# A change to a kernel

A Trainium2 kernel in Tile. Each change is traced through the code before it is run; then its result is given, and at the end why.

## The inputs

From the reference program:

~~~python
D_MODEL = 1024
BATCH = 1
SEQ = 128
DEPTH = 2
DEC_BATCH = 1
DEC_SEQ = 1024
PAST_LEN = 256
GRID_W = 64
N_MIXERS = 2
N_POOL_LAYERS = (DEPTH + 1) // 2
N_SSD_LAYERS = DEPTH // 2
POOL_WINDOWS = (2, 4, 8, 16)
POOL_GROUPS = len(POOL_WINDOWS)
POOL_CH = D_MODEL // POOL_GROUPS
D_INNER = 2 * D_MODEL
HEAD_DIM = 64
SSD_HEADS = D_INNER // HEAD_DIM
SSD_GROUPS = 8
HEADS_PER_GROUP = SSD_HEADS // SSD_GROUPS
D_STATE = 128
D_CONV = 4
CHUNK = 128
CONV_CH = D_INNER + 2 * SSD_GROUPS * D_STATE
IN_PROJ_COLS = D_INNER + CONV_CH + 2 * SSD_HEADS
NORM_GROUP = D_INNER // SSD_GROUPS
FFN_HIDDEN = -(-8 * D_MODEL // (3 * 256)) * 256
ALPHA = float((2 * DEPTH) ** 0.25)
BETA = float((8 * DEPTH) ** -0.25)
LN_EPS = 1e-5
RMS_EPS = 1e-5
kernel_name = "hybrid_pool_ssd_diffusion_step"
_drawn_inputs = setup_inputs
def setup_inputs(seed: int = 0) -> dict:
    key = jax.random.key(seed)
    ks = jax.random.split(key, 24)
    f32 = jnp.float32
    nrm = lambda k, shape, s: jax.random.normal(k, shape, f32) * s
    dt0 = jnp.exp(jax.random.uniform(ks[11], (N_SSD_LAYERS, 2, SSD_HEADS), f32, np.log(1e-3), np.log(1e-1)))
    return {
        "x_prompt": nrm(ks[0], (BATCH, SEQ, D_MODEL), 1.0),
        "x_sample": nrm(ks[1], (DEC_BATCH, DEC_SEQ, D_MODEL), 1.0),
        "c": nrm(ks[2], (DEC_BATCH, D_MODEL), 1.0),
        "state_ssm": nrm(ks[3], (DEC_BATCH, N_SSD_LAYERS, 2, SSD_HEADS, HEAD_DIM, D_STATE), 0.5),
        "c_ctx": nrm(ks[4], (D_MODEL,), 1.0),
        "w_ada": nrm(ks[5], (DEPTH, D_MODEL, 6 * D_MODEL), 0.5 * D_MODEL ** -0.5),
        "b_ada": nrm(ks[6], (DEPTH, 6 * D_MODEL), 0.02),
        "w_pool": nrm(ks[7], (N_POOL_LAYERS, POOL_GROUPS, POOL_CH, POOL_CH), BETA * POOL_CH ** -0.5),
        "pool_scale": 1.0 + nrm(ks[8], (N_POOL_LAYERS, D_MODEL), 0.02),
        "ssd_w_in": nrm(ks[9], (N_SSD_LAYERS, D_MODEL, IN_PROJ_COLS), D_MODEL ** -0.5),
        "ssd_conv_w": nrm(ks[10], (N_SSD_LAYERS, D_CONV, CONV_CH), D_CONV ** -0.5),
        "ssd_conv_b": nrm(ks[12], (N_SSD_LAYERS, CONV_CH), 0.02),
        "ssd_dt_bias": dt0 + jnp.log(-jnp.expm1(-dt0)),
        "ssd_a_log": jnp.log(jax.random.uniform(ks[13], (N_SSD_LAYERS, 2, SSD_HEADS), f32, 1.0, 16.0)),
        "ssd_d": 1.0 + nrm(ks[14], (N_SSD_LAYERS, SSD_HEADS), 0.02),
        "ssd_norm_w": 1.0 + nrm(ks[15], (N_SSD_LAYERS, D_INNER), 0.02),
        "ssd_w_out": nrm(ks[16], (N_SSD_LAYERS, D_INNER, D_MODEL), BETA * D_INNER ** -0.5),
        "ffn_w_in": nrm(ks[17], (DEPTH, D_MODEL, 2 * FFN_HIDDEN), D_MODEL ** -0.5),
        "ffn_w_out": nrm(ks[18], (DEPTH, FFN_HIDDEN, D_MODEL), BETA * FFN_HIDDEN ** -0.5),
        "ln1_g": 1.0 + nrm(ks[19], (DEPTH, D_MODEL), 0.02),
        "ln1_b": nrm(ks[20], (DEPTH, D_MODEL), 0.02),
        "ln2_g": 1.0 + nrm(ks[21], (DEPTH, D_MODEL), 0.02),
        "ln2_b": nrm(ks[22], (DEPTH, D_MODEL), 0.02),
    }
def setup_inputs(seed=0):
    import zlib
    import numpy as np
    out = dict(_drawn_inputs(seed))
    spreads = {}
    factors = {}
    for name, (base, spread) in spreads.items():
        noise = np.random.default_rng([zlib.crc32(name.encode()), seed]).standard_normal(out[name].shape)
        drawn = base * np.exp(spread * noise) if base else spread * noise
        out[name] = __import__('jax').numpy.asarray(drawn.astype(out[name].dtype))
    for name, factor in factors.items():
        out[name] = (out[name] * factor).astype(out[name].dtype)
    return out
~~~

## The kernel

This version passes the check below. Parts that the changes do not touch are left out, as marked.

~~~python
import itertools
from contextlib import ExitStack
import numpy as np
import concourse.bass as bass
import concourse.tile as tile
from concourse import mybir
from concourse.masks import make_identity
from concourse._compat import with_exitstack
F16 = mybir.dt.float16
F32 = mybir.dt.float32
I32 = mybir.dt.int32
AF = mybir.ActivationFunctionType
# ... lines 13 to 15 left out
P = 128
DM = 1024
KD = DM // P
TS, TP = 1024, 128
NT = TS + TP
CW = 384
NCH = 3
HID = 2816
KH = HID // P
DI = 2048
NG = 8
ALPHA = float(4.0 ** 0.25)
EPS = 1e-5
GRID_W = 64
WINS = (2, 4, 8, 16)
SW = 256.0
SX = 16.0
INV = 1.0 / (SW * SX)
XW = 1158
PO = 1027
NCHK = 9
# ... lines 37 to 42 stand in the diff
VB = 26
ARENA = VOFF + VB * CW * 4
SEGS = [[(0, 384, 0)], [(0, 384, 0)], [(0, 256, 0), (256, 384, 1)]]
GW = [384, 384, 387]
GSEG = [[(0, 384, 0, 0)], [(0, 384, 0, 0)], [(0, 256, 0, 0), (256, 384, 1, 3)]]
def _tables():
    bands, bandp, inv = [], [], []
    rows = TS // GRID_W
    for g, k in enumerate(WINS):
        left, right = k // 2, k - 1 - k // 2
        rel = np.arange(k + 1)[None, :, None]
# ... lines 54 to 58 left out
        bands.append(ok.reshape(P, -1))
        i, j = np.arange(P)[:, None], np.arange(P)[None, :]
        bandp.append((i >= j - left) & (i <= j + right))
# ... lines 62 to 64 left out
        inv += [1.0 / (SX * cnt(rows)), 1.0 / cnt(GRID_W), 1.0 / (SX * cnt(TP))]
# ... lines 66 to 68 left out
def hybrid_kernel(ctx: ExitStack, tc: tile.TileContext, x_prompt, x_sample, c, state_ssm, c_ctx, w_ada, b_ada, w_pool,
                  pool_scale, ssd_w_in, ssd_conv_w, ssd_conv_b, ssd_dt_bias, ssd_a_log, ssd_d, ssd_norm_w, ssd_w_out,
                  ffn_w_in, ffn_w_out, ln1_g, ln1_b, ln2_g, ln2_b, t_band, t_bandp, t_inv,
                  y_prompt, y_sample, new_state, stop=None, dbg=None):
    nc = tc.nc
    mm = nc.tensor.matmul
    cst = ctx.enter_context(tc.tile_pool(name="cst", bufs=1))
    wp = ctx.enter_context(tc.tile_pool(name="wp", bufs=1))
# ... lines 77 to 81 left out
    def view(off, shape, dt=F32):
        n = int(np.prod(shape)) * (4 if dt == F32 else 2)
        n4 = (n + 3) // 4
        assert off % 4 == 0 and off + n <= ARENA, (off, shape)
        a = arena[:, off // 4:off // 4 + n4]
        if dt != F32:
            a = a.bitcast(dt)
        if len(shape) > 1:
            names = "abcdef"[:len(shape)]
            a = a.rearrange(f"p ({' '.join(names)}) -> p {' '.join(names)}", **dict(zip(names[1:], shape[1:])))
        return a
    class Ring:
        def __init__(self, off, shape, dt, n):
            size = (int(np.prod(shape)) * (4 if dt == F32 else 2) + 3) // 4 * 4
            self.bufs = [view(off + i * size, shape, dt) for i in range(n)]
            self.end = off + n * size
            self.at = 0
        def __call__(self):
            self.at += 1
            return self.bufs[(self.at - 1) % len(self.bufs)]
# ... lines 102 to 105 left out
    def tmp(tag, w=CW):
        return tp.tile([P, w], F32, tag=tag, bufs=TMP[tag], name=nm(tag))
# ... lines 108 to 113 left out
    def release(*tiles):
        for a in tiles:
            vfree.append(vheld.pop(id(a))[1])
    def htile():
        return vtile((2, CW), F16)
    def psum(tag, shape):
        return pp.tile(shape, F32, tag=tag, bufs=3 if tag == "mm" else 1, name=nm(tag))
# ... lines 121 to 172 left out
    def ada(l, v, both=False):
        ps = psum("b2", [P, 512])
        for kp in range(4):
            ws = []
            for b in range(2):
                tag = ("ws", 3) if b == 0 or not both else ("wh", 6)
                w = wp.tile([P, 2, 512], F32, tag=tag[0], bufs=tag[1], name=nm("wa"))
                src = w_ada[l, :, v * DM + b * 512:v * DM + (b + 1) * 512]
                nc.sync.dma_start(w, src.rearrange("(j k p) n -> k p j n", j=2, k=4)[kp])
                ws.append(w)
            for b in range(2):
                for j in range(2):
                    q = 2 * j + b
                    mm(ps[32 * q:32 * q + 32, :], scT[:, j * 4 + kp, :], ws[b][:, j, :], start=kp == 0, stop=kp == 3)
            yield
        ev = wp.tile([P, 512], F32, tag="ws", bufs=3, name=nm("ev"))
        nc.scalar.copy(ev, ps)
        pt = psum("b3", [P, 4, 2, 2, 32])
        for blk in range(4):
            nc.tensor.transpose(pt[:, blk], ev[:, blk * P:(blk + 1) * P], ident)
        for b in range(2):
            out = mod[l][:, v, 4 * b:4 * b + 4, :]
            bias = bada[:, l, v, 4 * b:4 * b + 4].unsqueeze(2).to_broadcast([P, 4, 2])
            nc.vector.tensor_tensor(out=out, in0=pt[:, :, 0, b, 0:2], in1=bias, op=ALU.add)
            nc.vector.tensor_tensor(out=out, in0=pt[:, :, 1, b, 0:2], in1=out, op=ALU.add)
        if v in (1, 4):
            nc.vector.tensor_scalar(out=mod[l][:, v], in0=mod[l][:, v], scalar1=1.0, scalar2=None, op0=ALU.add)
        yield
    def run(gen):
        for _ in gen:
            pass
    def run_some(gen, n):
        for _ in range(n):
            next(gen, None)
    def chain(*gens):
        for g_ in gens:
            yield from g_
    def bc2(col):
        return col.unsqueeze(2).to_broadcast([P, KD, 2])
    def mod_affine(l, s, nl, v):
        a = cst.tile([P, KD, 2], F32, name=nm("ma"))
        b = cst.tile([P, KD, 2], F32, name=nm("mb"))
        nc.vector.tensor_tensor(out=a, in0=mod[nl][:, v + 1], in1=bc2(lng[s][:, l]), op=ALU.mult)
        nc.vector.tensor_scalar(out=a, in0=a, scalar1=SX, scalar2=None, op0=ALU.mult)
        nc.vector.tensor_tensor(out=b, in0=mod[nl][:, v + 1], in1=bc2(lnb[s][:, l]), op=ALU.mult)
        nc.vector.tensor_tensor(out=b, in0=b, in1=mod[nl][:, v], op=ALU.add)
        nc.vector.tensor_scalar(out=b, in0=b, scalar1=SX, scalar2=None, op0=ALU.mult)
        return a, b
    def gate(l, v, mul=None, scale=INV):
        g = cst.tile([P, KD, 2], F32, name=nm("gate"))
        nc.vector.tensor_scalar(out=g, in0=mod[l][:, v], scalar1=scale, scalar2=None, op0=ALU.mult)
# ... lines 224 to 230 stand in the diff
        wh = wp.tile([P, 2, 8, P], F16, tag="wh", bufs=6, name=nm("wh"))
# ... lines 232 to 238 stand in the diff
        for wh, n in whs:
            for i in range(n):
                mm(ps, wh[:, 0, i, :cols], rhs(k, 0), start=k == 0, stop=False)
                mm(ps, wh[:, 0, i, :cols], rhs(k, 1), start=False, stop=False)
                mm(ps, wh[:, 1, i, :cols], rhs(k, 0), start=False, stop=k == nk - 1)
                k += 1
                if k == nk and done:
                    done()
                yield
    def product(ps, whs, rhs, cols=P):
        run(product_steps(ps, whs, rhs, cols))
    def weave(main, ns, filler, nf):
        due = 0.0
        for _ in main:
            due += nf / ns
            while due >= 0.999:
                due -= 1.0
                next(filler, None)
        run(filler)
    def ln_stats_add(st, m, cc, d):
        sd, sq = st["acc"][cc]
        if m == 0:
            st["first"][cc] = d
            nc.scalar.activation(sq, d, AF.Square)
            return
        q = tmp("sq")
        nc.scalar.activation(q, d, AF.Square)
        if m < KD - 1 or cc < NCH - 1:
            nc.gpsimd.tensor_tensor(out=sd, in0=st["first"][cc] if m == 1 else sd, in1=d, op=ALU.add)
            nc.gpsimd.tensor_tensor(out=sq, in0=sq, in1=q, op=ALU.add)
        if m == KD - 1:
            st["ps"][cc] = (psum("b0", [P, CW]), psum("b1", [P, CW]))
            for ps, a, b in zip(st["ps"][cc], (sd, sq), (d, q)):
                mm(ps, onesd, a, start=True, stop=cc < NCH - 1)
                if cc == NCH - 1:
                    mm(ps, onesd, b, start=False, stop=True)
    def new_stats(off):
        acc = [view(off + cc * 2 * CW * 4, [2, CW]) for cc in range(NCH)]
        return {"ps": {}, "acc": [(a[:, 0], a[:, 1]) for a in acc], "first": {}}
    def ln_moments(st, cc):
        p1, p2 = st["ps"][cc]
        mean, var = st["acc"][cc]
        nc.scalar.copy(mean, p1)
        nc.scalar.activation(var, p1, AF.Square)
        nc.vector.tensor_tensor(out=var, in0=p2, in1=var, op=ALU.subtract)
        nc.scalar.activation(var, var, AF.Sqrt, bias=eps)
        nc.vector.reciprocal(var, var)
    def spill(d, m, cc, l, s, ax_dst):
        ax = tmp("axo")
        nc.scalar.activation(ax, d, AF.Identity, scale=axg[s][:, l, m:m + 1], bias=axb[s][:, l, m:m + 1])
        nc.sync.dma_start(ax_dst[m, cc], ax)
        if dbg and (l, s) in dbg:
            o = tmp("axo")
            nc.scalar.activation(o, d, AF.Identity, scale=lng[s][:, l, m:m + 1], bias=lnb[s][:, l, m:m + 1])
            nc.sync.dma_start(dbg[l, s][m * P:(m + 1) * P, cc * CW:(cc + 1) * CW], o)
    def modulated(d, m, cc, affine, h):
        a, b = affine
        t = tmp("t")
        hh = h[m, cc] = htile()
        for s0, s1, q in SEGS[cc]:
            nc.scalar.activation(hh[:, 0, s0:s1], d[:, s0:s1], AF.Identity, scale=a[:, m, q:q + 1], bias=b[:, m, q:q + 1])
            if m % 2:
                nc.scalar.activation(t[:, s0:s1], d[:, s0:s1], AF.Identity, scale=a[:, m, q:q + 1], bias=b[:, m, q:q + 1])
            else:
                nc.vector.tensor_scalar(out=t[:, s0:s1], in0=d[:, s0:s1], scalar1=a[:, m, q:q + 1],
                                        scalar2=b[:, m, q:q + 1], op0=ALU.mult, op1=ALU.add)
        nc.vector.tensor_tensor(out=hh[:, 1], in0=t, in1=hh[:, 0], op=ALU.subtract)
    def ln_chunk(st, dt, cc, l, s, affine, ax_dst, h):
        mean, rstd = st["acc"][cc]
        for m in range(KD):
            d = dt[m, cc]
            nc.gpsimd.tensor_tensor(out=d, in0=d, in1=mean, op=ALU.subtract)
            nc.vector.tensor_tensor(out=d, in0=d, in1=rstd, op=ALU.mult)
            modulated(d, m, cc, affine, h)
            spill(d, m, cc, l, s, ax_dst)
            release(d)
            yield
    def ax_scratch(name):
        return dp.tile([KD, NCH, P, CW], F32, name=name)
    def residual(dt, st, m, cc, ps, g, ax_src, segs=None):
        axl = tmp("axl")
        nc.sync.dma_start(axl, ax_src[m, cc])
        d = dt[m, cc] = vtile()
        for s0, s1, q, off in segs or GSEG_PLAIN[cc]:
            nc.vector.scalar_tensor_tensor(out=d[:, s0:s1], in0=ps[:, s0 + off:s1 + off], scalar=g[:, m, q:q + 1],
# ... lines 324 to 343 stand in the diff
    bandp = view(78080, [4 * P], F16)
    zero16 = view(79104, [P], F16)
    wph = view(79360, [2, 4, 2, 256], F16)
    invb = view(87552, [4, NT])
    ninv = t_inv.shape[1] // 4
    invs = view(105984, [4, ninv])
    ident16 = view(109312, [P], F16)
    nc.vector.tensor_copy(ident16, ident)
    nc.vector.memset(zero16, 0.0)
    xv = {}
    for t in range(NCHK):
        nc.sync.dma_start(xt[t], x_sample[0, t * P:(t + 1) * P, :] if t < 8 else x_prompt[0])
    nc.sync.dma_start(invs.rearrange("p a b -> p (a b)"), t_inv.to_broadcast([P, 4 * ninv]))
    for gi in range(4):
        rows = TS // GRID_W
        nc.gpsimd.tensor_tensor(out=invb[:, gi, :TS].rearrange("p (r c) -> p r c", r=rows),
                                in0=invs[:, gi, :rows].unsqueeze(2).to_broadcast([P, rows, GRID_W]),
                                in1=invs[:, gi, rows:rows + GRID_W].unsqueeze(1).to_broadcast([P, rows, GRID_W]),
                                op=ALU.mult)
        nc.gpsimd.tensor_copy(invb[:, gi, TS:], invs[:, gi, rows + GRID_W:])
    for t in range(NCHK):
        nc.scalar.activation(xhl[:, t, 0], xt[t], AF.Copy, scale=SX)
        nc.vector.scalar_tensor_tensor(out=xhl[:, t, 1], in0=xt[t], scalar=SX, in1=xhl[:, t, 0], op0=ALU.mult,
                                       op1=ALU.subtract)
        if t % 3 == 2:
            cc = t // 3
            for m in range(KD):
                ps = psum("mm", [P, CW])
                for i in range(3):
                    for hl in range(2):
                        mm(ps[:, i * P:(i + 1) * P], xhl[:, 3 * cc + i, hl, m * P:(m + 1) * P], ident16, start=hl == 0,
                           stop=hl == 1)
                xv[m, cc] = vtile()
                nc.scalar.activation(xv[m, cc], ps, AF.Copy, scale=1.0 / SX)
    for dst, src in ((band, t_band), (bandp, t_bandp)):
        for c0 in range(0, src.shape[1], DM):
            c1 = min(c0 + DM, src.shape[1])
            bst = wp.tile([P, DM], F32, tag="ws", bufs=3, name=nm("bst"))
            nc.sync.dma_start(bst[:, :c1 - c0], src[:, c0:c1])
            nc.vector.tensor_copy(dst[:, c0:c1], bst[:, :c1 - c0])
    for v in (0, 1):
        run(ada(0, v, True))
    band_at = [0]
    for k in WINS:
        band_at.append(band_at[-1] + (k + 1) * GRID_W)
    for cc in range(NCH):
        nr = 6 if cc < 2 else 4
        for m in range(KD):
# ... lines 392 to 394 left out
            ps = psum("mm", [P, CW])
            mm(ps, zero16, xhl[:, 0, 0, 0:CW], start=True, stop=False)
            ops = []
            for t in range(8):
                r0, r1 = max(6 * cc, 2 * t - right), min(6 * cc + nr, 2 * t + 2 + left)
                if r0 >= r1:
                    continue
                rel = band_at[gi] + (r0 - 2 * t + right) * GRID_W
                for hl in range(2):
                    ops.append((ps[:, (r0 - 6 * cc) * GRID_W:(r1 - 6 * cc) * GRID_W],
                                xhl[:, t, hl, m * P:(m + 1) * P], band[:, rel:rel + (r1 - r0) * GRID_W]))
            if cc == 2:
                for hl in range(2):
                    ops.append((ps[:, 256:384], xhl[:, 8, hl, m * P:(m + 1) * P], bandp[:, gi * P:(gi + 1) * P]))
            for i, (out, a, b) in enumerate(ops):
                mm(out, a, b, start=False, stop=i == len(ops) - 1)
            nc.vector.tensor_tensor(out=wm[m, cc], in0=ps, in1=invb[:, gi, cc * CW:(cc + 1) * CW], op=ALU.mult)
    for gi in range(0, 4, 2):
        wst = wp.tile([P, 2, 2, 256], F32, tag="ws", bufs=3, name=nm("wst"))
        nc.sync.dma_start(wst, w_pool[0, gi:gi + 2].rearrange("g (k p) d -> p g k d", p=P))
        nc.scalar.activation(wph[:, 0, gi:gi + 2], wst, AF.Copy, scale=SW)
        nc.vector.scalar_tensor_tensor(out=wph[:, 1, gi:gi + 2], in0=wst, scalar=SW, in1=wph[:, 0, gi:gi + 2],
                                       op0=ALU.mult, op1=ALU.subtract)
    for v in (2, 3, 4):
        run(ada(0, v, True))
    g_pool = gate(0, 2, pscale, INV / ALPHA)
    eps0 = cst.tile([P, 1], F32, name="eps0")
# ... lines 422 to 429 stand in the diff
            for o in range(2):
                m = 2 * gi + o
# ... lines 432 to 441 stand in the diff
                                               op1=ALU.subtract)
                mixed.append(mx)
            for o in range(2):
                m = 2 * gi + o
                ps = psum("mm", [P, CW])
                ops = []
                for k2 in range(2):
                    for wl, xl in ((0, 0), (0, 1), (1, 0)):
                        ops.append((wph[:, wl, gi, k2, o * P:(o + 1) * P], mixed[k2][:, xl]))
                for i, (a, b) in enumerate(ops):
                    mm(ps, a, b, start=i == 0, stop=i == len(ops) - 1)
                d = xv[m, cc]
                for s0, s1, q in SEGS[cc]:
# ... lines 455 to 532 stand in the diff
                    if cc == 1:
                        run(gens[0])
        return gens[1:]
    ax1 = ax_scratch("ax1")
    h1 = {}
    def ln_mid(st, dts, cc):
        if cc == 0:
            ln_mid.aff = mod_affine(0, 1, 1, 0)
        return ln_chunk(st, dts, cc, 0, 1, ln_mid.aff, ax1, h1)
    usc = dp.tile([NCHK, 64, P], F32, name="usc")
    esc = dp.tile([NCHK, 64, P], F32, name="esc")
    convw = columns([rowsof(ssd_conv_w[0])], "colC").rearrange("p (k t) -> p k t", k=4)
    convb = colB[:, 64:96]
    for half in (convw, convb):
        nc.vector.tensor_scalar(out=half, in0=half, scalar1=0.5, scalar2=None, op0=ALU.mult)
    tri = cst.tile([P, 2, P], F32, name="tri")
    nc.vector.memset(tri, 1.0)
    for d in range(2):
        sg = 1 - 2 * d
        nc.gpsimd.affine_select(out=tri[:, d], in_=tri[:, d], compare_op=ALU.is_ge, fill=0.0, base=0, pattern=[[sg, P]],
                                channel_multiplier=-sg)
    dcol = cst.tile([P, 16], F32, name="dcol")
    dbc = tmp("sg", 32)
    nc.sync.dma_start(dbc, ssd_d[0:1, :].to_broadcast([P, 32]))
    for e in range(2):
        nc.vector.tensor_copy(dcol[64 * e:64 * e + 64, :],
                              dbc[64 * e:64 * e + 64, :].rearrange("p (t e) -> p t e", e=2)[:, :, e])
    nw16 = cst.tile([P, 16], F32, name="nw16")
    nc.vector.tensor_scalar(out=nw16, in0=normw, scalar1=SX * INV / 2, scalar2=None, op0=ALU.mult)
    dtb = cst.tile([64, 2], F32, name="dtb")
    nc.sync.dma_start(dtb[:, 0:1], ssd_dt_bias[0].rearrange("d (h o) -> (d h) o", o=1))
    nc.sync.dma_start(dtb[:, 1:2], ssd_a_log[0].rearrange("d (h o) -> (d h) o", o=1))
# ... lines 565 to 571 stand in the diff
        return
    ax3 = ax_scratch("ax3")
    h2 = {}
    w_in = ssd_w_in[0]
    XB = XW * 4
    raws = [view(0, [XW]), view(XB, [XW]), view(2 * XB, [XW]), view(3 * XB, [XW])]
    xpair = [view(4 * XB, [2, XW]), view(2 * XB, [2, XW])]
    at = 6 * XB
    tabs = []
    for _ in range(5):
        tabs.append(view(at, [NCHK, 64]))
        at += NCHK * 64 * 4
    dt_tok, u_tok, nu_tok, dec, dte = tabs
    bt, ct_ = view(at, [XW]), view(at + XB, [XW])
    at += 2 * XB
    rings = {}
    for key, shape, n in (("tok", [3 * P], 3), ("xe", [2, 256], 1), ("cb", [2, P], 2),
                          ("ub", [2, 4, P], 3), ("eb", [2, P], 5), ("sf", [256], 3), ("pd", [256], 2),
                          ("tb", [2, P], 2), ("nrm", [3, NCHK], 1), ("stf", [8, 256], 1)):
        rings[key] = Ring(at, shape, F32, n)
        if key == "ub":
            acc_at = DT_AT = at
        at = rings[key].end
    yr = [view(at + i * 4 * YW * 2, [2, 2, YW], F16) for i in range(2)]
    ybuf = {g: yr[g % 2] for g in range(NG)}
    ybuf[6] = view(0, [2, 2, YW], F16)
# ... lines 598 to 602 left out
    def hrhs(cc):
        return lambda k, hl: h1[k, cc][:, hl]
    def dt_chunk(cc, w):
        ps = psum("mm", [64, CW])
        product(ps, [(w, KD)], hrhs(cc), cols=64)
        x, e, s, a, da, *uTs = (view(DT_AT + i * CW * 4, [CW])[:64] if i != 4 else view(DT_AT + i * CW * 4, [192]) for i in range(7))
        nc.scalar.activation(x, ps, AF.Identity, scale=INV, bias=dtb[:, 0:1])
        nc.scalar.activation(e, x, AF.Abs)
        nc.scalar.activation(e, e, AF.Exp, scale=-1.0)
        nc.vector.tensor_scalar(out=s, in0=e, scalar1=2.0, scalar2=None, op0=ALU.add)
# ... lines 613 to 617 left out
        for k in (13, 11, 9, 7, 5, 3):
            nc.vector.scalar_tensor_tensor(out=a, in0=a, scalar=1.0 / k, in1=s2, op0=ALU.add, op1=ALU.mult)
# ... lines 620 to 633 left out
        pu = psum("b1", [P, 3, 64])
# ... lines 635 to 638 left out
        mm(pe, onesd, da, start=True, stop=True)
# ... lines 640 to 649 left out
        for fn, dst, uT in ((AF.Copy, usc, uTs[0]), (AF.Exp, esc, uTs[1])):
# ... lines 651 to 655 left out
        ps = psum("mm", [P, CW])
# ... lines 657 to 662 left out
        return product_steps(ps, [(w, KD)], hrhs(cc), done=done)
# ... lines 664 to 672 left out
        for cc in range(NCH):
# ... lines 674 to 683 left out
    def hd(t, g, cidx, d):
# ... lines 685 to 687 left out
    def cached(g, d, o):
        s0 = tmp("axl", 256).rearrange("p (t n) -> p t n", t=2)
# ... lines 690 to 714 left out
    def load_eb(g, cidx, d):
        eb = rings["eb"]()
        src = esc[cidx].rearrange("(d g t e) i -> d g e t i", d=2, g=8, t=2)[d, g]
# ... lines 718 to 720 left out
    def backward(g):
# ... lines 722 to 738 left out
        for cidx in list(range(7, -1, -1)) + [8]:
            o = col(cidx)
            ub = rings["ub"]()
            src = usc[cidx].rearrange("(d g r) i -> g d r i", d=2, g=8)[g]
# ... lines 743 to 779 left out
            if cidx == 8:
                final = [rings["sf"]() for _ in range(2)]
# ... lines 782 to 818 left out
    def z_all(g, zss):
        ws = z_w(g)
        for cc in range(NCH):
# ... lines 822 to 828 left out
    def norm(g):
        xp, y = xpair[g % 2], ybuf[g]
        v, rs, u = (nrm[:, i] for i in range(3))
        for cc in range(NCH):
            a, b = cc * CW, cc * CW + GW[cc]
            sq = []
# ... lines 835 to 852 left out
        for cc in range(NCH):
# ... lines 854 to 876 left out
    def part_w(q, m2):
        src = ssd_w_out[0][q * 512:(q + 1) * 512, m2 * 256:(m2 + 1) * 256]
        st = wp.tile([P, 4, 256], F32, tag="ws", bufs=3, name=nm("ws"))
        nc.sync.dma_start(st, src.rearrange("(k p) n -> p k n", p=P))
        wh = wp.tile([P, 2, 4, 256], F16, tag="wh", bufs=6, name=nm("wh"))
# ... lines 882 to 885 left out
    def partial_steps(q):
        src, dst = ax_at[0], ax_scratch(f"ax2_{q}")
        ax_at[0] = dst
        for m2 in range(KD // 2):
            w = part_w(q, m2)
            for m in (2 * m2, 2 * m2 + 1):
                for cc in range(NCH):
                    held = (m * NCH + cc) % 2
                    axl = vtile() if held else tmp("axl")
# ... lines 895 to 906 left out
        for i, (c0, ct, dst) in enumerate(bl):
# ... lines 908 to 918 left out
    ws = [load_w(w_in[:, c0:c0 + P]) for c0, _, _ in bl]
# ... lines 920 to 928 left out
    def finish(g, zss):
        state = stf[:, 7]
        pieces = conv3(raws[0], bt, bl[2][1]) if g + 1 < NG else iter(())
        for cidx in range(8):
            state = forward(g, cidx, state)
            next(pieces, None)
            if cidx % 3 == 2 or cidx == 7:
                gated(g, cidx // 3, zss[cidx // 3])
            if cidx == 7 and g + 1 < NG:
                run(conv3(raws[1], ct_, bl[3][1]))
            yield
    nb = 37
    after = iter(())
# ... lines 942 to 955 left out
        after = norm(g)
    run(after)
    release(*h1.values())
    dts, st = {}, new_stats(acc_at)
    ws = [part_w(3, m2) for m2 in range(4)]
    lead = []
    for cc in range(NCH):
        for m in range(KD):
            ps = psum("mm", [P, 387])
            run(part_steps(ps, 3, cc, ws[m // 2], (m % 2) * P))
            residual(dts, st, m, cc, ps, g1s, ax_at[0], segs=GSEG[cc])
        ln_moments(st, cc)
        lead.append(ln_chunk(st, dts, cc, 1, 0, aff3, ax3, h2))
        if cc == 1:
            run(lead[0])
    lead = lead[1:]
    if stop == "ssd":
        for g_ in lead:
            run(g_)
        return
    tm = view(VOFF, [NCHK, DM])
    gb = view(ACC, [2, DM])
    stats = view(ACC + 8 * DM, [NCHK, 3, 6])
    mv = view(ACC + 8 * DM + NCHK * 72, [NCHK, 2])
    for i, row in enumerate((ln2_g, ln2_b)):
        nc.sync.dma_start(gb[:, i], row[1:2, :].to_broadcast([P, DM]))
    def final(m, cc, ps, g, ax_src):
        axl, d = tmp("axl"), tmp("t")
        nc.sync.dma_start(axl, ax_src[m, cc])
        for s0, s1, q in SEGS[cc]:
            nc.vector.scalar_tensor_tensor(out=d[:, s0:s1], in0=ps[:, s0:s1], scalar=g[:, m, q:q + 1],
                                           in1=axl[:, s0:s1], op0=ALU.mult, op1=ALU.add)
        pt = psum(f"b{m % 4}", [P, 3, P])
        for i in range(3):
            nc.tensor.transpose(pt[:, i], d[:, i * P:(i + 1) * P], ident)
        ts = slice(3 * cc, 3 * cc + 3)
        nc.scalar.copy(tm[:, ts, m * P:(m + 1) * P], pt)
        for i, (m0, m1) in enumerate(((0, 4), (4, 7), (7, 8))):
            if m + 1 == m1:
                for t in range(3 * cc, 3 * cc + 3):
                    nc.vector.bn_stats(stats[:, t, i], tm[:, t, m0 * P:m1 * P])
        if m < KD - 1:
            return
        for t in range(3 * cc, 3 * cc + 3):
            nc.vector.bn_aggr(mv[:, t], stats[:, t].rearrange("p a b -> p (a b)"))
        mean, rstd = mv[:, ts, 0], mv[:, ts, 1]
        nc.scalar.activation(rstd, rstd, AF.Sqrt, bias=eps)
        nc.vector.reciprocal(rstd, rstd)
        nc.vector.scalar_tensor_tensor(out=mean, in0=mean, scalar=-1.0, in1=rstd, op0=ALU.mult, op1=ALU.mult)
        for t in range(3 * cc, 3 * cc + 3):
            dst = y_sample[0, t * P:(t + 1) * P] if t < 8 else y_prompt[0]
            for hf in range(2):
                fs = slice(hf * 512, hf * 512 + 512)
                y = tm[:, t, fs]
                nc.scalar.activation(y, y, AF.Identity, scale=mv[:, t, 1:2], bias=mv[:, t, 0:1])
                nc.vector.tensor_tensor(out=y, in0=y, in1=gb[:, 0, fs], op=ALU.mult)
# ... lines 1012 to 1018 stand in the diff
_OUTS = [((1, 128, 1024), 'float32'), ((1, 1024, 1024), 'float32'), ((1, 1, 2, 32, 64, 128), 'float32')]
def kernel(**inputs):
    import concourse.bacc as _bacc
    from concourse.bass_utils import run_bass_kernel_spmd as _run
    nc = _bacc.Bacc("TRN2", target_bir_lowering=False, num_devices=1)
    arrays, args = {}, []
    for name in _INS:
        a = np.ascontiguousarray(inputs[name])
        arrays[f"in_{name}_dram"] = a
        args.append(nc.dram_tensor(f"in_{name}_dram", a.shape, mybir.dt.from_np(a.dtype), kind="ExternalInput").ap())
    for name, a in zip(("band", "bandp", "inv"), _tables()):
        arrays[f"t_{name}_dram"] = a
        args.append(nc.dram_tensor(f"t_{name}_dram", a.shape, mybir.dt.from_np(a.dtype), kind="ExternalInput").ap())
    for i, (shape, dtype) in enumerate(_OUTS):
        dt = mybir.dt.from_np(np.dtype(dtype))
        args.append(nc.dram_tensor(f"out_{i}_dram", shape, dt, kind="ExternalOutput").ap())
# ... lines 1035 to 1038 left out
~~~

## The check

Each version is built for the chip and then run in the instruction-level simulator with its race detector on. The run must end, and the outputs must be finite and agree with the reference within bounds. A version can fail by a data race, a semaphore race, a deadlock, NaN or inf, wrong values, a read of memory that it has not written, or a refusal by the build. The simulator fills memory that was never written with NaN and refuses most reads of bytes that still belong to an earlier tile. Tile gives a tile its slot at its first write; tiles of one tag take their slots in the order in which the code first writes them, while other ready work may be reordered; a deadlock over slots is found when the kernel is built.

## Change 1, to the kernel above

~~~diff
--- before.py
+++ after.py
@@ -37,6 +37,10 @@
 ZF = 16
 NY = 3
 SIDE = 1
+SUBP = (0, 0, 0)
+MULP = (0, 0, 0)
+SUBH = (0, 1)
+ACCP = (1, 1)
 YW = 1156
 TMP = {"sg": 2, "sq": 2, "axl": 2, "axo": 2, "t": 2}
 VOFF = 111616
@@ -224,7 +228,7 @@
         if mul is not None:
             nc.vector.tensor_tensor(out=g, in0=g, in1=bc2(mul), op=ALU.mult)
         return g
-    def load_w(src, cols=P):
+    def load_w(src, cols=P, staged=False):
         nk = src.shape[0] // P
         st = wp.tile([P, 8, P], F32, tag="ws", bufs=3, name=nm("ws"))
         nc.sync.dma_start(st[:, :nk, :cols], src.rearrange("(k p) n -> p k n", p=P))
@@ -232,7 +236,7 @@
         nc.scalar.activation(wh[:, 0, :nk, :cols], st[:, :nk, :cols], AF.Copy, scale=SW)
         nc.vector.scalar_tensor_tensor(out=wh[:, 1, :nk, :cols], in0=st[:, :nk, :cols], scalar=SW,
                                        in1=wh[:, 0, :nk, :cols], op0=ALU.mult, op1=ALU.subtract)
-        return wh
+        return (wh, st) if staged else wh
     def product_steps(ps, whs, rhs, cols=P, done=None):
         nk = sum(n for _, n in whs)
         k = 0
@@ -324,20 +328,23 @@
                                            in1=axl[:, s0:s1], op0=ALU.mult, op1=ALU.add)
         ln_stats_add(st, m, cc, d)
     GSEG_PLAIN = [[(a, b, q, 0) for a, b, q in seg] for seg in SEGS]
-    def first_block(units, gens):
+    def first_block(units, gens, steps=9):
         for cc in range(NCH):
             us = units(cc)
             gen = gens[cc] if cc < len(gens) else iter(())
-            per = -(-9 // len(us))
+            per = -(-steps // len(us))
             for u in us:
                 run_some(gen, per)
                 u()
             run(gen)
+    def pair_w(l, j, staged=False):
+        return [load_w(ffn_w_in[l, :, c * HID + j * P:c * HID + (j + 1) * P], staged=staged) for c in range(2)]
     ax = ax_scratch("ax0")
     h = {}
     xhl = view(0, [NCHK, 2, DM], F16)
-    mxr = Ring(0, [2, CW], F16, 4)
+    mxr = Ring(3 * 2 * CW * 2, [2, CW], F16, 4)
     hxr = Ring(mxr.end, [CW], F32, 4)
+    PACC = hxr.end
     wm = {(m, cc): view(36864 + (cc * KD + m) * CW * 4, [CW]) for m in range(KD) for cc in range(NCH)}
     xt = [view(36864 + t * DM * 4, [DM]) for t in range(NCHK)]
     band = view(73728, [t_band.shape[1]], F16)
@@ -422,8 +429,9 @@
     nc.vector.memset(eps0, EPS / ALPHA ** 2)
     sh1, sc1 = mod[0][:, 0], mod[0][:, 1]
     side = chain(ada(0, 5), *[ada(1, v) for v in range(5)])
-    for cc in range(NCH):
-        acc, mean, rstd = (view(12288 + (3 * cc + i) * CW * 4, [CW]) for i in range(3))
+    aff = mod_affine(0, 0, 0, 3)
+    def pool_chunk(cc):
+        acc, mean, rstd = (view(PACC + (3 * cc + i) * CW * 4, [CW]) for i in range(3))
         for gi in range(4):
             mixed = []
             run_some(side, SIDE)
@@ -432,10 +440,11 @@
                 w = wm[m, cc]
                 hx = hxr()
                 for s0, s1, q in SEGS[cc]:
-                    for dst, src in ((w, w), (hx, xv[m, cc])):
-                        nc.scalar.activation(dst[:, s0:s1], src[:, s0:s1], AF.Identity, scale=sc1[:, m, q:q + 1],
-                                             bias=sh1[:, m, q:q + 1])
-                nc.gpsimd.tensor_tensor(out=w, in0=w, in1=hx, op=ALU.subtract)
+                    nc.scalar.activation(w[:, s0:s1], w[:, s0:s1], AF.Identity, scale=sc1[:, m, q:q + 1],
+                                         bias=sh1[:, m, q:q + 1])
+                    nc.vector.tensor_scalar(out=hx[:, s0:s1], in0=xv[m, cc][:, s0:s1], scalar1=sc1[:, m, q:q + 1],
+                                            scalar2=sh1[:, m, q:q + 1], op0=ALU.mult, op1=ALU.add)
+                (nc.gpsimd if SUBH[m % 2] else nc.vector).tensor_tensor(out=w, in0=w, in1=hx, op=ALU.subtract)
                 mx = mxr()
                 nc.scalar.activation(mx[:, 0], w, AF.Copy, scale=SX)
                 nc.vector.scalar_tensor_tensor(out=mx[:, 1], in0=w, scalar=SX, in1=mx[:, 0], op0=ALU.mult,
@@ -455,78 +464,175 @@
                     nc.vector.scalar_tensor_tensor(out=d[:, s0:s1], in0=ps[:, s0:s1], scalar=g_pool[:, m, q:q + 1],
                                                    in1=d[:, s0:s1], op0=ALU.mult, op1=ALU.add)
                 if m:
-                    nc.gpsimd.tensor_tensor(out=acc, in0=xv[0, cc] if m == 1 else acc, in1=d, op=ALU.add)
+                    (nc.gpsimd if ACCP[m % 2] else nc.vector).tensor_tensor(out=acc, in0=xv[0, cc] if m == 1 else acc, in1=d, op=ALU.add)
+            yield
         p1 = psum("b0", [P, CW])
         mm(p1, onesd, acc, start=True, stop=True)
         nc.scalar.copy(mean, p1)
         p2 = psum("b1", [P, CW])
         for m in range(KD):
             d = xv[m, cc]
-            nc.vector.tensor_tensor(out=d, in0=d, in1=mean, op=ALU.subtract)
+            (nc.gpsimd if SUBP[cc] else nc.vector).tensor_tensor(out=d, in0=d, in1=mean, op=ALU.subtract)
             sq = tmp("sq")
             nc.scalar.activation(sq, d, AF.Square)
             mm(p2, onesd, sq, start=m == 0, stop=m == KD - 1)
+            yield
         nc.scalar.activation(rstd, p2, AF.Sqrt, bias=eps0)
         nc.vector.reciprocal(rstd, rstd)
         for m in range(KD):
             d = xv[m, cc]
-            nc.vector.tensor_tensor(out=d, in0=d, in1=rstd, op=ALU.mult)
+            (nc.gpsimd if MULP[cc] else nc.vector).tensor_tensor(out=d, in0=d, in1=rstd, op=ALU.mult)
             spill(d, m, cc, 0, 0, ax)
-    aff = mod_affine(0, 0, 0, 3)
-    def modulated_chunk(cc):
-        for m in range(KD):
-            modulated(xv[m, cc], m, cc, aff, h)
-            release(xv[m, cc])
-            yield
-    run(modulated_chunk(0))
-    lead = [modulated_chunk(1), modulated_chunk(2)]
+            modulated(d, m, cc, aff, h)
+            release(d)
+            yield
+    run(pool_chunk(0))
+    ws0 = [pair_w(0, j) for j in range(3)]
+    lead = [pool_chunk(1), pool_chunk(2)]
     if stop == "pool":
         for g_ in lead:
             run(g_)
         return
+    HJ = KH // 2
+    HB = HJ * NCH * 2 * CW * 2
+    TB = 111616 - 20 * 2 * CW * 2
     ACC = KH * NCH * 2 * CW * 2
-    def ffn(l, h, ax_src, lead, first, side, ln_of, final=None):
-        w_in, w_out = ffn_w_in[l], ffn_w_out[l]
-        hid = {(j, cc): view((cc * KH + j) * 2 * CW * 2, [2, CW], F16) for j in range(KH) for cc in range(NCH)}
+    s_tmp = Ring(HB, [4, P], F32, 3)
+    s_blk = Ring(s_tmp.end, [5, 2, 4, P], F16, 2)
+    t_blk = [[view(111616 - (i * 5 + k + 1) * 2 * CW * 2, [2, CW], F16) for k in range(5)] for i in range(4)]
+    assert s_blk.end <= TB
+    def ffn(l, h, ax_src, lead, ws, side, ln_of, final=None):
+        w_out = ffn_w_out[l]
+        hid = {(j, cc): view((cc * HJ + j % HJ) * 2 * CW * 2, [2, CW], F16) for j in range(KH) for cc in range(NCH)}
         def hrhs(cc):
             return lambda k, hl: h[k, cc][:, hl]
-        def pair_w(j):
-            return (load_w(w_in[:, j * P:(j + 1) * P]), load_w(w_in[:, HID + j * P:HID + (j + 1) * P]))
         def unit(j, cc, w):
             pg = psum("mm", [P, CW])
             product(pg, [(w[0], KD)], hrhs(cc))
-            sg = tmp("sg")
-            nc.scalar.activation(sg, pg, AF.Silu, scale=INV)
+            sg = silu(pg)
             pu = psum("mm", [P, CW])
             product(pu, [(w[1], KD)], hrhs(cc))
-            nc.vector.scalar_tensor_tensor(out=sg, in0=pu, scalar=SX * INV, in1=sg, op0=ALU.mult, op1=ALU.mult)
+            store_hidden(j, cc, sg, pu, SX * INV)
+        def stream_sums():
+            for k in range(4):
+                f = []
+                for (kk, cc), tag in zip(((k, 0), (k, 1), (k + 4, 0), (k + 4, 1)), ("sq", "sq", "t", "t")):
+                    x = tmp(tag)
+                    nc.gpsimd.tensor_tensor(out=x, in0=h[kk, cc][:, 0], in1=h[kk, cc][:, 1], op=ALU.add)
+                    f.append(x)
+                b11, b12, b21, b22 = f
+                for i, (x, y, op) in enumerate(((b11, b22, ALU.add), (b12, b22, ALU.subtract), (b21, b11, ALU.subtract),
+                                                (b11, b12, ALU.add), (b21, b22, ALU.add))):
+                    o, t = t_blk[k][i], tmp(("axl", "axo")[i % 2])
+                    nc.vector.tensor_tensor(out=t, in0=x, in1=y, op=op)
+                    nc.scalar.copy(o[:, 0], t)
+                    nc.vector.tensor_tensor(out=o[:, 1], in0=t, in1=o[:, 0], op=ALU.subtract)
+                yield
+        def strassen_w(j):
+            (wg, sg), (wu, su) = pair_w(l, j, True)
+            a11, a12, a21, a22 = sg[:, 0:4], sg[:, 4:8], su[:, 0:4], su[:, 4:8]
+            blk = s_blk()
+            for i, (x, y, op) in enumerate(((a11, a22, ALU.add), (a21, a22, ALU.add), (a11, a12, ALU.add),
+                                            (a21, a11, ALU.subtract), (a12, a22, ALU.subtract))):
+                t = s_tmp()
+                nc.gpsimd.tensor_tensor(out=t, in0=x, in1=y, op=op)
+                nc.scalar.activation(blk[:, i, 0], t, AF.Copy, scale=SW)
+                nc.vector.scalar_tensor_tensor(out=blk[:, i, 1], in0=t, scalar=SW, in1=blk[:, i, 0], op0=ALU.mult,
+                                               op1=ALU.subtract)
+            return wg, wu, blk
+        def store_hidden(j, cc, gate_, up, k):
+            nc.vector.scalar_tensor_tensor(out=gate_, in0=up, scalar=k, in1=gate_, op0=ALU.mult, op1=ALU.mult)
             hd = hid[j, cc]
-            nc.scalar.copy(hd[:, 0], sg)
-            nc.vector.tensor_tensor(out=hd[:, 1], in0=sg, in1=hd[:, 0], op=ALU.subtract)
-        ws = [pair_w(j) for j in range(first)]
-        first_block(lambda cc: [lambda j=j: unit(j, cc, ws[j]) for j in range(first)], lead)
-        n = 0
+            nc.scalar.copy(hd[:, 0], gate_)
+            nc.vector.tensor_tensor(out=hd[:, 1], in0=gate_, in1=hd[:, 0], op=ALU.subtract)
+        def silu(x):
+            sg = tmp("sg")
+            nc.scalar.activation(sg, x, AF.Silu, scale=INV)
+            return sg
+        def strassen_unit(j, w):
+            wg, wu, blk = w
+            def prod(a, b):
+                ps = psum("mm", [P, CW])
+                for k in range(4):
+                    for i, (wl, xl) in enumerate(((0, 0), (0, 1), (1, 0))):
+                        mm(ps, a(wl, k), b(k)[:, xl], start=k + i == 0, stop=k == 3 and i == 2)
+                return ps
+            def S(i):
+                return lambda hl, k: blk[:, i, hl, k]
+            def T(i):
+                return lambda k: t_blk[k][i]
+            def a11(hl, k):
+                return wg[:, hl, k]
+            def a22(hl, k):
+                return wu[:, hl, 4 + k]
+            m3 = tmp("axl")
+            nc.scalar.copy(m3, prod(a11, T(1)))
+            m2 = tmp("axo")
+            nc.scalar.copy(m2, prod(S(1), lambda k: h[k, 0]))
+            e = tmp("sq")
+            nc.gpsimd.tensor_tensor(out=e, in0=m3, in1=m2, op=ALU.subtract)
+            f = tmp("t")
+            nc.scalar.copy(f, prod(S(2), lambda k: h[k + 4, 1]))
+            nc.gpsimd.tensor_tensor(out=m3, in0=m3, in1=f, op=ALU.add)
+            g1 = silu(m3)
+            m4 = prod(a22, T(2))
+            nc.vector.tensor_tensor(out=f, in0=m4, in1=f, op=ALU.subtract)
+            nc.vector.tensor_tensor(out=m2, in0=m4, in1=m2, op=ALU.add)
+            m1 = prod(S(0), T(0))
+            nc.vector.tensor_tensor(out=e, in0=m1, in1=e, op=ALU.add)
+            nc.vector.tensor_tensor(out=f, in0=m1, in1=f, op=ALU.add)
+            m6 = prod(S(3), T(3))
+            nc.vector.tensor_tensor(out=e, in0=m6, in1=e, op=ALU.add)
+            store_hidden(j, 1, g1, e, SX * INV)
+            m7 = prod(S(4), T(4))
+            nc.vector.tensor_tensor(out=f, in0=m7, in1=f, op=ALU.add)
+            store_hidden(j, 0, silu(f), m2, SX * INV)
+        def out_w(m, half):
+            r0 = half * HJ * P
+            return [(load_w(w_out[r0 + k0 * P:r0 + k1 * P, m * P:(m + 1) * P]), k1 - k0) for k0, k1 in ((0, 8), (8, HJ))]
+        def out_product(cc, w, half):
+            ps = psum("mm", [P, CW])
+            product(ps, w, lambda k, hl: hid[half * HJ + k, cc][:, hl])
+            return ps
+        first = len(ws)
+        nxt = []
+        def prepare():
+            nxt.append(strassen_w(first))
+            yield
+            yield from stream_sums()
+        first_block(lambda cc: [lambda j=j: unit(j, cc, ws[j]) for j in range(first)], lead + [prepare()], 9 if l else 21)
+        release(*[h[k, 1] for k in range(4)], *[h[k, 0] for k in range(4, KD)])
+        g = gate(l, 5)
         for j in range(first, KH):
-            w = pair_w(j)
-            for cc in range(NCH):
-                unit(j, cc, w)
-                n += 1
-                if n % 3 != 0 or n > 30:
-                    next(side, None)
+            if j == HJ:
+                ax_half = ax_scratch(f"axh{l}")
+                for m in range(KD):
+                    w = out_w(m, 0)
+                    for cc in range(NCH):
+                        axl = tmp("axl")
+                        nc.sync.dma_start(axl, ax_src[m, cc])
+                        ps = out_product(cc, w, 0)
+                        for s0, s1, q in SEGS[cc]:
+                            nc.vector.scalar_tensor_tensor(out=axl[:, s0:s1], in0=ps[:, s0:s1], scalar=g[:, m, q:q + 1],
+                                                           in1=axl[:, s0:s1], op0=ALU.mult, op1=ALU.add)
+                        nc.sync.dma_start(ax_half[m, cc], axl)
+            w = nxt.pop() if nxt else strassen_w(j)
+            strassen_unit(j, w)
+            run_some(side, 1)
+            unit(j, 2, w)
+            run_some(side, 1)
         run(side)
-        release(*h.values())
-        g = gate(l, 5)
+        release(*[h[k, cc] for k in range(KD) for cc in range(NCH) if (cc, k // 4) not in ((1, 0), (0, 1))])
         dts, st = {}, new_stats(ACC) if ln_of else None
         gens = []
         for m in range(KD):
-            ws = [(load_w(w_out[k0 * P:k1 * P, m * P:(m + 1) * P]), k1 - k0) for k0, k1 in ((0, 8), (8, 16), (16, 22))]
+            w = out_w(m, 1)
             for cc in range(NCH):
-                ps = psum("mm", [P, CW])
-                product(ps, ws, lambda k, hl: hid[k, cc][:, hl])
+                ps = out_product(cc, w, 1)
                 if ln_of is None:
-                    final(m, cc, ps, g, ax_src)
+                    final(m, cc, ps, g, ax_half)
                     continue
-                residual(dts, st, m, cc, ps, g, ax_src)
+                residual(dts, st, m, cc, ps, g, ax_half)
                 if m == KD - 1:
                     ln_moments(st, cc)
                     gens.append(ln_of(st, dts, cc))
@@ -565,7 +671,7 @@
     acol = cst.tile([64, 1], F32, name="acol")
     nc.scalar.activation(acol, dtb[:, 1:2], AF.Exp)
     nc.vector.tensor_scalar(out=acol, in0=acol, scalar1=-1.0, scalar2=None, op0=ALU.mult)
-    lead = ffn(0, h, ax, lead, 3, side, ln_mid)
+    lead = ffn(0, h, ax, lead, ws0, side, ln_mid)
     if stop == "ffn0":
         for g_ in lead:
             run(g_)
@@ -1012,7 +1118,7 @@
                 eng = nc.vector if hf and t % 3 != 1 else nc.gpsimd
                 eng.tensor_tensor(out=y, in0=y, in1=gb[:, 1, fs], op=ALU.add)
                 nc.sync.dma_start(dst[:, fs], y)
-    ffn(1, h2, ax3, lead, 3, ada(1, 5), None, final)
+    ffn(1, h2, ax3, lead, [pair_w(1, j) for j in range(3)], ada(1, 5), None, final)
 _INS = ['x_prompt', 'x_sample', 'c', 'state_ssm', 'c_ctx', 'w_ada', 'b_ada', 'w_pool', 'pool_scale', 'ssd_w_in',
         'ssd_conv_w', 'ssd_conv_b', 'ssd_dt_bias', 'ssd_a_log', 'ssd_d', 'ssd_norm_w', 'ssd_w_out', 'ffn_w_in',
         'ffn_w_out', 'ln1_g', 'ln1_b', 'ln2_g', 'ln2_b']
~~~

### Trace

**1. Diff hunks, in order.**
- Constants SUBP, MULP, SUBH and ACCP choose gpsimd or vector.
- `load_w` can also return its staging tile (tag "ws", 3 bufs) beside the "wh" tile (6 bufs).
- `first_block` gains `steps`; `pair_w` moves outward.
- `mxr` starts at 4608, `hxr` follows it, and `PACC = hxr.end`.
- The pool loop becomes the generator `pool_chunk`, with `modulated` and `release` folded in; `aff` is built earlier.
- `ffn` gets Strassen blocks: arena rings `s_tmp`, `s_blk`, fixed `t_blk`, `hid` halved to HJ=11, a DRAM scratch `axh{l}`, and `gate(l, 5)` moved up.
- Both call sites change: `ws0` for layer 0, three `pair_w(1, j)` for layer 1.

**2. Pool arena offsets.** A block is 1536 bytes. `mxr` covers 4608 to 10752, `hxr` covers 10752 to 16896, and PACC covers 16896 to 30720. During first-block cc=0, `hid` (j 0..2) writes 0 to 4608, outside `mxr`. During cc=1 it writes (11+j)*1536, so 16896 to 21504. Pool chunk 2 then uses PACC from 26112. `wm` begins at 36864 and cc=2 hidden tiles begin at 33792, ending at 38400 for j=2; by then chunk 0's `wm` has been consumed. The layout holds.

**3. Slots for `h`.** `xv` holds 24 of VB=26 slots. `modulated` takes one and `release(d)` returns one in the same trip, so at most 25 are held. `aff` needs mod[0] v=3 and 4, written by `run(ada(0, v, True))` for v in (2, 3, 4). That closes.

**4. Can "wh" deadlock?** `ws0` holds six "wh" tiles, and `prepare` calls `strassen_w(3)` before unit(0, 2) is emitted. Tiles seven and eight need the slots of `ws0[0]`, whose last readers are unit(0, 2)'s matmuls. Those matmuls need "mm" banks, `h[k, 2]` and tag "sg", and no later "wh" or "ws" tile. `stream_sums` uses "sq", "t", "axl" and "axo", with no dependence on the waiting weights. Ready work may pass the waiting write, so no cycle forms.

**5. Strassen algebra.** Rows are gate/up, inner halves are k 0..3 and 4..7, columns are cc 0 and 1. The S list is a11+a22, a21+a22, a11+a12, a21-a11, a12-a22; the T list is b11+b22, b12-b22, b21-b11, b11+b12, b21+b22. Then m3+M5 is gate at cc=1; m4+m2 is up at cc=0; M1+(M3-M2)+M6 is up at cc=1; M1+M4-M5+M7 is gate at cc=0. All four are the standard combinations. Each vector operation has at most one PSUM input (`m4`, `m1`, `m6`, `m7`), and gpsimd only gets SBUF copies, as the Trainium skill's PSUM page requires. Accumulation starts at k+i==0 and stops at k=3, i=2.

**6. Strassen space.** HB = 11\*3\*1536 = 50688. `s_tmp` ends at 56832 and `s_blk` at 77312. TB = 111616-30720 = 80896, so the assert holds.

**7. Early release of `h`.** h[0..3, 1] and h[4..7, 0] go after the first block. Later units read h[k, 0] for k<4, h[k+4, 1] and h[k, 2]. The last release excludes (cc, k//4) equal to (1,0) and (0,1), so nothing is popped twice.

**8. Halved hidden buffer.** At j==11 the first half is consumed into `ax_half`; then j=11 reuses j%11=0. The out-product with half=1 reads hid[11+k], written by j 11..21. The residual and `final` both read `ax_half`, carrying the first half's sum.

**9. Gate in layer 0.** Is mod[0][:, 5] written before `g = gate(l, 5)`? `side` begins with ada(0, 5), which has five yields. The three pool chunks each do `run_some(side, SIDE)` four times, twelve steps in all, and the last chunk ends inside the first block. The mod write comes in step five. It is written in time.

**10. Gate in layer 1.** The call is `ffn(1, h2, ax3, lead, [...], ada(1, 5), None, final)`. Inside, `first_block` advances only `lead + [prepare()]`, never `side`. Next come `release(...)` and `g = gate(l, 5)`, which emits a vector `tensor_scalar` reading `mod[1][:, 5]`. Does anything write it earlier? The layer 0 chain is `*[ada(1, v) for v in range(5)]`, so v is 0..4. Generator ada(1, 5) is first advanced by `run_some(side, 1)` after strassen_unit(3); its two writes to `mod[1][:, 5]` come in its fifth step. The old code had `run(side)` before `g = gate(l, 5)`; the move removed that order. The read therefore precedes the first write in program order, and dependency tracking orders the late write after the read. The allocation of `mod` is in left-out lines, but every printed producer of v=5 follows the read. These bytes are unwritten, so NaN.

**11. `gb` in layer 1.** `gb = view(ACC, [2, DM])` occupies 101376 to 109568 and is loaded before ffn(1). `t_blk` covers 80896 to 111616, and `stream_sums` writes it in ffn(1)'s first block. The ln2 gain and bias rows are overwritten before `final` reads them. Overlap tracking orders these accesses without restoring the values. This is a second fault, giving wrong values, met later.

**12. Weighing.** Both faults hold on every schedule. The gate read comes first: layer 1's modulation v=5 is read before anything has written it. The `gb` overwrite would spoil values even without it. The forecast is a failure by a read of never-written memory.

Verdict before the run: it reads memory that it has not written, or goes out of bounds (chance of passing: 3 in 100).

### Result

The version read memory that it had not written, or went out of bounds.

~~~text
RuntimeError: Attempt to read data for sbuf tensor mod1_125 (id: 23) accessed memory that's uninitialized
~~~

## Trying a fix

Step 10 found it: `mod1_125` in the message is the layer 1 modulation tile, and `g = gate(l, 5)` reads `mod[1][:, 5]` before `ada(1, 5)` has advanced. Step 11's overwritten `gb` is mended too.

~~~diff
--- before.py
+++ after.py
@@ -603,7 +603,7 @@
         first_block(lambda cc: [lambda j=j: unit(j, cc, ws[j]) for j in range(first)], lead + [prepare()], 9 if l else 21)
         release(*[h[k, 1] for k in range(4)], *[h[k, 0] for k in range(4, KD)])
-        g = gate(l, 5)
         for j in range(first, KH):
             if j == HJ:
+                g = gate(l, 5)
                 ax_half = ax_scratch(f"axh{l}")
                 for m in range(KD):
@@ -1084,9 +1084,10 @@
     stats = view(ACC + 8 * DM, [NCHK, 3, 6])
     mv = view(ACC + 8 * DM + NCHK * 72, [NCHK, 2])
-    for i, row in enumerate((ln2_g, ln2_b)):
-        nc.sync.dma_start(gb[:, i], row[1:2, :].to_broadcast([P, DM]))
     def final(m, cc, ps, g, ax_src):
         axl, d = tmp("axl"), tmp("t")
         nc.sync.dma_start(axl, ax_src[m, cc])
+        if m == 0 and cc == 0:
+            for i, row in enumerate((ln2_g, ln2_b)):
+                nc.sync.dma_start(gb[:, i], row[1:2, :].to_broadcast([P, DM]))
         for s0, s1, q in SEGS[cc]:
             nc.vector.scalar_tensor_tensor(out=d[:, s0:s1], in0=ps[:, s0:s1], scalar=g[:, m, q:q + 1],
~~~

Units 3 to 10 advance `side` sixteen times before `j == HJ`, and `ada(1, 5)` writes its modulation in its fifth step, so the gate now follows it. The `gb` rows load at the first `final`, after the last `t_blk` read, and are first used at `m == KD - 1`. No space or slot is added. What remains is a fault in left-out lines or Strassen rounding beyond the bounds; a pass is likely. Chance of passing: 82 in 100.

The patched version passed the check.

The run confirms that both edits together pass the check. It tested neither hunk alone, so the `gb` move is not proven necessary by a run, and the patched version was not run on a chip. The patch cures the fault: the gate now follows its producer, with no added barrier. All of the Strassen work stays. Given up is the load of the `gb` rows ahead of the ffn(1) call.

## Why change 1 failed

A value must be produced earlier in program order than its read, because dependency tracking orders accesses but cannot supply a value that comes later. The rule is the check's own: a version can fail by a read of memory that it has not written. Before the change, `run(side)` drained the generator ahead of `g = gate(l, 5)` for both layers.

On a chip, whatever bytes lay there would scale the ffn output through `g` and so reach both y outputs.

The trace in hindsight. Step 10 decided it, and the run bears it out. One false statement in step 10: "its two writes to `mod[1][:, 5]`". The loop `for b in range(2)` issues two `tensor_tensor` per trip, so there are four writes, all in the fifth step; the argument is unaffected.

The second fault, in step 11, did not show in the failing run. `stream_sums` is emitted before the gate, but the reads of `gb` in `final` come later, and the run stopped before them. Its overlap is real by the printed offsets: `gb` at 101376 to 109568 lies inside `t_blk` at 80896 to 111616. The patched version loads `gb` inside `final`, after the last `t_blk` read. The effect of that overwrite alone was not run. The pass fits the conclusions of steps 2 to 9, though it tests none of them singly.

To carry over. When a read of a generator-produced value is moved ahead of the call that drains the generator, count for each caller how many steps have run by then. One layer may be fed early by other code while another is not.
